# A change to a kernel

A Trainium2 kernel in Tile. Each change is traced through the code before it is run; then its result is given, and at the end why.

## The inputs

From the reference program:

~~~python
D_MODEL = 2048
BATCH = 1
SEQ = 512
DEPTH = 1
N_META = 16
CONV_W = D_MODEL // 2
N_CONV_GROUPS = 16
CONV_K = 3
RWKV_W = D_MODEL // 2
HEAD_N = 64
N_RWKV_HEADS = RWKV_W // HEAD_N
DECAY_LORA = 96
AAA_LORA = 96
GATE_LORA = 256
D_FF = 5632
FFN_K = 3
RMS_EPS = 1e-6
GN_EPS = 64e-5
DECAY_SCALE = math.exp(-0.5)
CONV_COLS = 3 * CONV_W
RWKV_COLS = 3 * RWKV_W + DECAY_LORA + AAA_LORA + GATE_LORA
IN_COLS = CONV_COLS + RWKV_COLS
kernel_name = "hymba_conv_rwkv7_hybrid_layer"
_drawn_inputs = setup_inputs
def setup_inputs(seed: int = 0) -> dict:
    key = jax.random.key(seed)
    ks = jax.random.split(key, 24)
    f32 = jnp.float32
    nrm = lambda k, shape, s: jax.random.normal(k, shape, f32) * s
    d = D_MODEL
    return {
        "x": nrm(ks[0], (BATCH, SEQ, d), 1.0),
        "meta_tokens": nrm(ks[1], (N_META, d), 1.0),
        "g_pre_mix": 1.0 + nrm(ks[2], (d,), 0.05),
        "w_in": nrm(ks[3], (d, IN_COLS), d ** -0.5),
        "conv_w": nrm(ks[4], (CONV_K, CONV_W), CONV_K ** -0.5),
        "mu_rwkv": jax.random.uniform(ks[5], (RWKV_COLS,), f32, 0.1, 0.9),
        "w_decay_up": nrm(ks[6], (DECAY_LORA, RWKV_W), 0.1 * DECAY_LORA ** -0.5),
        "w0": nrm(ks[7], (RWKV_W,), 0.5) - 0.5,
        "a_up": nrm(ks[8], (AAA_LORA, RWKV_W), 0.1 * AAA_LORA ** -0.5),
        "a0": nrm(ks[9], (RWKV_W,), 0.1),
        "g_up": nrm(ks[10], (GATE_LORA, RWKV_W), GATE_LORA ** -0.5),
        "k_k": 0.85 + nrm(ks[11], (RWKV_W,), 0.05),
        "k_a": 1.0 + nrm(ks[12], (RWKV_W,), 0.05),
        "r_k": nrm(ks[13], (N_RWKV_HEADS, HEAD_N), 0.1),
        "ln_x_w": 1.0 + nrm(ks[14], (RWKV_W,), 0.05),
        "ln_x_b": nrm(ks[15], (RWKV_W,), 0.02),
        "w_out": nrm(ks[16], (CONV_W + RWKV_W, d), (CONV_W + RWKV_W) ** -0.5),
        "g_post_mix": 1.0 + nrm(ks[17], (d,), 0.05),
        "g_pre_ffn": 1.0 + nrm(ks[18], (d,), 0.05),
        "w_gate_up": nrm(ks[19], (d, 2 * D_FF), d ** -0.5),
        "conv_ffn": nrm(ks[20], (FFN_K, D_FF), FFN_K ** -0.5),
        "w_down": nrm(ks[21], (D_FF, d), D_FF ** -0.5),
        "g_post_ffn": 1.0 + nrm(ks[22], (d,), 0.05),
    }
def setup_inputs(seed=0):
    import zlib
    import numpy as np
    out = dict(_drawn_inputs(seed))
    spreads = {}
    factors = {'w_decay_up': 8.0,
     'a_up': 3.415,
     'a0': 2.672,
     'k_k': 8.0,
     'ln_x_w': 3.116,
     'ln_x_b': 7.673}
    for name, (base, spread) in spreads.items():
        noise = np.random.default_rng([zlib.crc32(name.encode()), seed]).standard_normal(out[name].shape)
        drawn = base * np.exp(spread * noise) if base else spread * noise
        out[name] = __import__('jax').numpy.asarray(drawn.astype(out[name].dtype))
    for name, factor in factors.items():
        out[name] = (out[name] * factor).astype(out[name].dtype)
    return out
~~~

## The kernel

This version passes the check below.

~~~python
import math
import concourse.bass as bass
import concourse.tile as tile
from concourse import mybir
F32 = mybir.dt.float32
F32R = mybir.dt.float32r
AF = mybir.ActivationFunctionType
ALU = mybir.AluOpType
AX = mybir.AxisListType
PSUM = bass.MemoryType.PSUM
DRAM = bass.MemoryType.DRAM
D = 2048
SEQ = 512
META = 16
L = SEQ + META
KT = D // 128
CW = 1024
NP = 8
C = 32
NC = 17
LP = NC * C
T0 = META - 2
TY = L - T0
FF = 5632
NF = FF // 128
GF = 4
NG = NF // GF
EPS = 1e-6
GN_EPS = 64e-5
DS = math.exp(-0.5)
def mark(n):
    pass
COLS = {}
NCOL = 0
for _n, _w in (("g_pre", KT), ("mu", 28), ("w0", NP), ("a0", NP), ("k_k", NP), ("k_a", NP), ("r_k", NP),
               ("lnw", NP), ("lnb", NP), ("conv_w", 3 * NP), ("g_post", KT), ("g_ffn", KT),
               ("conv_ffn", 3 * NF), ("g_post_ffn", KT)):
    COLS[_n] = NCOL
    NCOL += _w
T_WD, T_AD, T_GD, T_K, T_R, T_V, T_CC, T_CH, T_CB = 0, 1, 2, 4, 12, 20, 28, 36, 44
NT_IN = 52
KORD = (0, 1, 2, 3, 4, 5, 6, 8, 9, 10, 11, 12, 13, 14, 15, 7)
HP = 2000
D1, D2, D3 = 1.3, 1.3, 1.3
LAG, LATE, RELAX = 8, 6, 0
XB, N1, N2, N3, N4 = 6, 10, 5, 12, 5
PD1, PD2, PD3 = 3.0, 17.0, 2.0
ND, SD, ID, FC, LD, PO = 8.0, 12.0, 50.0, 0.66, 4.5, 4.0
def hymba(tc, I, out, ysp=None):
    nc = tc.nc
    V, S, G, PE, SP = nc.vector, nc.scalar, nc.gpsimd, nc.tensor, nc.sync
    from contextlib import ExitStack
    ctx = ExitStack()
    cp = ctx.enter_context(tc.tile_pool(name="cp", bufs=1))
    ap = ctx.enter_context(tc.tile_pool(name="ap", bufs=1))
    wp = ctx.enter_context(tc.tile_pool(name="wp", bufs=2))
    mp = ctx.enter_context(tc.tile_pool(name="mp", bufs=2, space=PSUM))
    dp = ctx.enter_context(tc.tile_pool(name="dp", bufs=1, space=DRAM))
    par = cp.tile([128, NCOL], F32, name="par")
    SP.dma_start(par, I["par"])
    cst = cp.tile([128, 256 + 64 + 32 + LP], F32, name="cst")
    z0 = cp.tile([128, 1], F32, name="z0")
    V.memset(z0, 0.0)
    S.activation(out=z0, in_=z0, func=AF.Copy, scale=1.0)
    ones = cst[:, 0:128]
    blk = cst[:, 128:256]
    gmask = cst[:, 256:320]
    amask = cst[:, 320:352]
    smask = cst[:, 352:352 + LP]
    omu = cp.tile([128, 28 + NP], F32, name="omu")
    V.tensor_scalar(out=omu[:, :28], in0=par[:, COLS["mu"]:COLS["mu"] + 28], scalar1=-1.0, scalar2=1.0,
                    op0=ALU.mult, op1=ALU.add)
    V.tensor_scalar(out=omu[:, 28:], in0=par[:, COLS["k_a"]:COLS["k_a"] + NP], scalar1=-1.0, scalar2=1.0,
                    op0=ALU.mult, op1=ALU.add)
    def pc(n, i):
        return par[:, COLS[n] + i:COLS[n] + i + 1]
    if ysp is None:
        ysp = dp.tile([KT, 128, TY], F32, name="ysp")
    def wload(src, into=None):
        raw = wp.tile([128, 512], F32, name="raw", bufs=4)
        SP.dma_start(raw, src)
        hi, lo = into or (wp.tile([128, 512], F32R, name="whi"), wp.tile([128, 512], F32R, name="wlo"))
        S.copy(hi, raw)
        V.tensor_tensor(out=lo, in0=raw, in1=hi.bitcast(F32), op=ALU.subtract)
        return hi, lo
    def gemm(src, mov, spans, first=None, into=None, kept=None):
        for ku in range(KT // 4):
            if kept is not None:
                hi, lo = kept[ku]
            else:
                hi, lo = wload(src[ku], into and into[ku]) if ku or first is None else first
            for k4 in range(4):
                k = ku * 4 + k4
                ws = slice(k4 * 128, k4 * 128 + 128)
                xh, xl = mov[k]
                for pi, (w, x) in enumerate(((hi, xh), (hi, xl), (lo, xh))):
                    for o, a, b in spans:
                        PE.matmul(o, w[:, ws], x[:, a:b], start=(k == 0 and pi == 0),
                                  stop=(k == KT - 1 and pi == 2))
                yield
    def run(g):
        for _ in g:
            pass
    def split(x, hi, lo, scale=None):
        if scale is None:
            S.copy(hi, x)
            V.tensor_tensor(out=lo, in0=x, in1=hi.bitcast(F32), op=ALU.subtract)
        else:
            S.activation(out=hi, in_=x, func=AF.Copy, scale=scale)
            V.scalar_tensor_tensor(out=lo, in0=x, scalar=scale, in1=hi.bitcast(F32), op0=ALU.mult, op1=ALU.subtract)
    def a_tiles(k, n):
        hi = ap.tile([128, L], F32R, name=f"ahi{k}")
        lo = ap.tile([128, L], F32R, name=f"alo{k}")
        return hi[:, :n], lo[:, :n]
    def rsqrt_guess(m, r, q):
        S.activation(out=r, in_=m, func=AF.Abs_reciprocal_sqrt)
        S.activation(out=q, in_=r, func=AF.Square)
        V.tensor_tensor(out=q, in0=m, in1=q, op=ALU.mult)
    def rms(ss, r, m, q, psp, tag, pb=2):
        n = r.shape[-1]
        ps = psp.tile([128, 512], F32, name="psn", tag=tag, bufs=pb)[:, :n]
        for i, x in enumerate(ss):
            PE.matmul(ps, ones, x, start=(i == 0), stop=(i == len(ss) - 1))
        V.tensor_scalar(out=m, in0=ps, scalar1=1.0 / D, scalar2=EPS, op0=ALU.mult, op1=ALU.add)
        rsqrt_guess(m, r, q)
        V.tensor_scalar(out=q, in0=q, scalar1=-0.5, scalar2=1.5, op0=ALU.mult, op1=ALU.add)
        V.tensor_tensor(out=r, in0=r, in1=q, op=ALU.mult)
    HL = ((0, 264), (264, 528))
    HY = ((0, 258), (258, TY))
    with tc.tile_pool(name="p1", bufs=1) as p1, tc.tile_pool(name="aux", bufs=2, space=PSUM) as aux, \
            tc.tile_pool(name="st", bufs=2, space=PSUM) as stp, tc.manual_schedule(engines={mybir.EngineType.PE}):
        SUV = []
        for i in range(3):
            t = p1.tile([128, 2, 2, 64], F32, name=f"SUV{i}")
            G.memset(t, 0.0)
            SUV.append(t)
        AT = p1.tile([128, 2, NC, C], F32, name="AT")
        xs = []
        ss = []
        for k in range(KT):
            xr = p1.tile([128, LP], F32, name="krv"[k % 3], bufs=2)[:, :L]
            SP.dma_start(xr, I["xT"][k])
            if k == 2:
                SP.dma_start(cst, I["cst"])
            if k == 0:
                first = wload(I["w_in"][0][0])
            hi, lo = a_tiles(k, L)
            split(xr, hi, lo, pc("g_pre", k))
            xs.append((hi, lo))
            sq = p1.tile([128, LP], F32, name=("sg", "al", "t1", "t2", "t3", "Pi")[k if k < 2 else 2 + k % 4])[:, :L]
            S.activation(out=sq, in_=xr, func=AF.Square)
            if k < 2:
                ss.append(sq)
            else:
                (G, V)[k % 2].tensor_tensor(out=ss[k % 2], in0=ss[k % 2], in1=sq, op=ALU.add)
        norm1 = []
        def inproj(t, halves, into=None):
            ps = mp.tile([128, 2, 512], F32, name="mps")
            yield from gemm(I["w_in"][t], xs, [(ps[:, i, :b - a], a, b) for i, (a, b) in enumerate(halves)],
                            first if t == 0 else None, into)
            return ps
        def evac(ps, t0, o, halves):
            rstd = norm1[0]
            if halves[0][1] - halves[0][0] == halves[1][1] - halves[1][0]:
                n = halves[0][1] - halves[0][0]
                a = halves[0][0]
                V.tensor_tensor(out=o[:, a - t0:a - t0 + 2 * n].rearrange("p (a b) -> p a b", a=2),
                                in0=ps[:, :, :n], in1=rstd[:, a:a + 2 * n].rearrange("p (a b) -> p a b", a=2),
                                op=ALU.mult)
            else:
                for i, (a, b) in enumerate(halves):
                    V.tensor_tensor(out=o[:, a - t0:b - t0], in0=ps[:, i, :b - a], in1=rstd[:, a:b], op=ALU.mult)
        def shift(ps, mi, o):
            z = p1.tile([128, L], F32, name="z", bufs=2)
            evac(ps, 0, z, HL)
            zm = p1.tile([128, L + 1], F32, name="zm")
            G.memset(zm[:, 0:1], 0.0)
            S.activation(out=zm[:, 1:], in_=z, func=AF.Copy, scale=pc("mu", mi))
            V.scalar_tensor_tensor(out=o, in0=z, scalar=omu[:, mi:mi + 1], in1=zm[:, :L], op0=ALU.mult, op1=ALU.add)
        def shifted(t, o):
            shift((yield from inproj(t, HL)), t, o)
        def auxmm(terms, a, b):
            ps = aux.tile([128, 512], F32, name="aux")
            for i, (w, x) in enumerate(terms):
                PE.matmul(ps[:, :b - a], w, x[:, a:b], start=(i == 0), stop=(i == len(terms) - 1))
            return ps[:, :b - a]
        wa = p1.tile([128, 2, L], F32, name="tt")
        gd = p1.tile([128, 2, L], F32, name="bb")
        def lora_in(t):
            if t == T_WD:
                wad = p1.tile([128, 2, 2, NC, 64], F32R, name="XR", bufs=2).rearrange("p a b c d -> p (a b c d)")
                wd, ad = inproj(t, HL), inproj(T_AD, HL, [
                    (wad[:, 1024 * i:1024 * i + 512], wad[:, 1024 * i + 512:1024 * i + 1024]) for i in range(KT // 4)])
                for _ in range(KT):
                    next(wd)
                    yield
                    if _ >= LAG:
                        next(ad)
                        yield
                for _ in range(max(0, LAG - LATE)):
                    next(ad)
                    yield
                ps0 = yield from wd
                rstd = p1.tile([128, L], F32, name="rstd")
                m, q = p1.tile([128, LP], F32, name="t1"), p1.tile([128, LP], F32, name="t2")
                for a, b in HL:
                    rms([x[:, a:b] for x in ss], rstd[:, a:b], m[:, a:b], q[:, a:b], aux, "aux")
                norm1.append(rstd)
                shift(ps0, t, wa[:, 0])
                S.activation(out=wa[:, 0], in_=wa[:, 0], func=AF.Tanh)
                shift((yield from ad), T_AD, wa[:, 1])
            else:
                o = gd[:, t - T_GD]
                yield from shifted(t, o)
                S.activation(out=o, in_=o, func=AF.Sigmoid)
        lsp = [[dp.tile([128, L], F32, name=f"l{n}{P}") for n in range(4)] for P in range(NP)]
        def lora(P, n):
            lw = p1.tile([128, L], F32, name="lw")[:, :256]
            if n < 2:
                SP.dma_start(lw[:, :128], I["lora"][P, :, 128 * n:128 * n + 128])
            else:
                SP.dma_start(lw, I["lora"][P, :, 256:])
            o = p1.tile([128, L], F32, name="lo")
            for a, b in HL:
                if n < 2:
                    ps = auxmm([(lw[:, :128], wa[:, n])], a, b)
                    S.activation(out=o[:, a:b], in_=ps, func=AF.Sigmoid, bias=pc(("w0", "a0")[n], P))
                else:
                    ps = auxmm([(lw[:, :128], gd[:, 0]), (lw[:, 128:], gd[:, 1])], a, b)
                    S.copy(o[:, a:b], ps)
            SP.dma_start(lsp[P][n], o)
            yield (0.9 if n < 2 else 1.8), LD
        def chunked(x):
            return x.rearrange("p (c s) -> p c s", s=C)
        st = {}
        def rkv(P):
            for nm, T in (("k", T_K), ("r", T_R), ("v", T_V)):
                o = p1.tile([128, LP], F32, name=nm, bufs=2)
                G.memset(o[:, L:], 0.0)
                yield from shifted(T + P, o[:, :L])
                st[nm, P] = o
        def prep(P):
            s, p = P // 2, P % 2
            if p == 0:
                st["s", s] = (p1.tile([128, 2, 2, NC, 64], F32, name="XR", bufs=2),
                              p1.tile([128, 2, NC], F32, name="PC", bufs=2))
            XR, PC = st["s", s]
            k, r, v = st.pop(("k", P)), st.pop(("r", P)), st.pop(("v", P))
            sg = p1.tile([128, LP], F32, name="sg")
            G.memset(sg[:, L:], 0.0)
            SP.dma_start(sg[:, :L], lsp[P][0])
            al = p1.tile([128, LP], F32, name="al")
            G.memset(al[:, L:], 0.0)
            SP.dma_start(al[:, :L], lsp[P][1])
            cs = sg
            V.tensor_tensor_scan(out=cs, data0=smask, data1=sg, initial=0.0, op0=ALU.mult, op1=ALU.add)
            Pp = p1.tile([128, NC, C + 1], F32, name="PP")
            G.memset(Pp[:, :, 0:1], 1.0)
            S.activation(out=Pp[:, :, 1:], in_=chunked(cs), func=AF.Exp, scale=-DS)
            G.tensor_scalar(out=PC[:, p], in0=Pp[:, :, C], scalar1=1.0, scalar2=None, op0=ALU.mult)
            Pi = p1.tile([128, LP], F32, name="Pi")
            S.activation(out=Pi, in_=cs, func=AF.Exp, scale=DS)
            kk = p1.tile([128, LP], F32, name="kk")
            S.activation(out=kk, in_=k, func=AF.Copy, scale=pc("k_k", P))
            t1 = p1.tile([128, LP], F32, name="t1")
            t2 = p1.tile([128, LP], F32, name="t2")
            S.activation(out=t1, in_=kk, func=AF.Square)
            t3 = p1.tile([128, LP], F32, name="t3")
            yield 0, PD1
            for a, b in HL:
                ps = auxmm([(blk, t1)], a, b)
                V.tensor_scalar(out=t2[:, a:b], in0=ps, scalar1=1e-24, scalar2=None, op0=ALU.max)
            yield 0.9, PD2
            rsqrt_guess(t2[:, :L], t3[:, :L], t1[:, :L])
            V.scalar_tensor_tensor(out=t3[:, :L], in0=kk[:, :L], scalar=-0.5, in1=t3[:, :L], op0=ALU.mult,
                                   op1=ALU.mult)
            V.scalar_tensor_tensor(out=kk[:, :L], in0=t1[:, :L], scalar=-3.0, in1=t3[:, :L], op0=ALU.add,
                                   op1=ALU.mult)
            for h in range(2):
                q = slice(64 * h, 64 * h + 64)
                V.scalar_tensor_tensor(out=XR[q, h, p, :, :C], in0=chunked(kk[q]), scalar=-1.0,
                                       in1=Pp[q, :, :C], op0=ALU.mult, op1=ALU.mult)
                G.tensor_tensor(out=XR[q, h, p, :, C:], in0=chunked(r[q]), in1=Pp[q, :, 1:], op=ALU.mult)
            bk = p1.tile([128, NC, 64], F32, name="bk")
            G.tensor_tensor(out=kk, in0=kk, in1=al, op=ALU.mult)
            V.tensor_tensor(out=bk[:, :, C:], in0=chunked(kk), in1=chunked(Pi), op=ALU.mult)
            G.tensor_scalar(out=al, in0=al, scalar1=pc("k_a", P), scalar2=omu[:, 28 + P:29 + P], op0=ALU.mult,
                            op1=ALU.add)
            G.tensor_tensor(out=k, in0=k, in1=al, op=ALU.mult)
            V.tensor_tensor(out=bk[:, :, :C], in0=chunked(k), in1=chunked(Pi), op=ALU.mult)
            for c0 in range(0, NC, 8):
                n = min(8, NC - c0)
                ps = aux.tile([128, 8, 64], F32, name="aux")
                for c in range(c0, c0 + n):
                    for h in range(2):
                        q = slice(64 * h, 64 * h + 64)
                        o = slice(64 - 64 * h, 128 - 64 * h)
                        PE.matmul(ps[o, c - c0], bk[q, c], XR[q, h, p, c], start=True, stop=True)
                for h in range(2):
                    o = slice(96 - 64 * h, 128 - 64 * h)
                    V.tensor_tensor(out=AT[32 - 32 * h:64 - 32 * h, p, c0:c0 + n], in0=ps[o, :n, :C],
                                    in1=amask[o].unsqueeze(1).to_broadcast([32, n, C]), op=ALU.mult)
                    o = slice(64 - 64 * h, 128 - 64 * h)
                    V.tensor_tensor(out=XR[o, h, p, c0:c0 + n], in0=ps[o, :n],
                                    in1=gmask[o].unsqueeze(1).to_broadcast([64, n, 64]), op=ALU.mult)
                yield 0.05 * n * 2, PD3
            for h in range(2):
                q = slice(64 * h, 64 * h + 64)
                G.tensor_tensor(out=XR[q, h, p, 1:], in0=XR[q, h, p, 1:],
                                in1=PC[q, p, :NC - 1].unsqueeze(2).to_broadcast([64, NC - 1, 64]), op=ALU.mult)
            V.scalar_tensor_tensor(out=t1, in0=r, scalar=pc("r_k", P), in1=k, op0=ALU.mult, op1=ALU.mult)
            b_ = p1.tile([128, L], F32, name="lo")
            for a, b in HL:
                ps = auxmm([(blk, t1)], a, b)
                V.tensor_tensor(out=b_[:, a:b], in0=ps, in1=v[:, a:b], op=ALU.mult)
            SP.dma_start(lsp[P][3], b_)
            bt = p1.tile([128, NC, 2, C], F32, name="bt", bufs=2)
            V.transpose(bt.rearrange("p c j s -> p (c j s)"), bk.rearrange("p c j -> p (c j)"))
            vt = p1.tile([128, LP], F32, name="vt", bufs=2)
            V.transpose(vt, v)
            st["m", P] = bt, vt
            yield 0.9, 0
        CH = ((0, 9), (9, NC))
        def moves(s):
            BK = [p1.tile([128, 2, 9 - i, 64], F32, name=f"BK{i}") for i in range(2)]
            VT = [p1.tile([128, 9 - i, 64], F32, name=f"VT{i}") for i in range(2)]
            for i, (c0, c1) in enumerate(CH):
                for p in range(2):
                    bt, vt = st["m", 2 * s + p]
                    for q in range(4):
                        h, f = q // 2, (q % 2) * 32
                        r = slice(32 * q, 32 * q + 32)
                        for j in range(2):
                            o = 64 - 64 * h + 32 * j
                            S.copy(BK[i][o:o + 32, p, :c1 - c0, f:f + 32], bt[r, c0:c1, j])
                        o = 64 - 64 * h + 32 * p
                        S.copy(VT[i][o:o + 32, :c1 - c0, f:f + 32], chunked(vt[r])[:, c0:c1])
            return BK, VT
        def inverse(s):
            d1 = dp.tile([4 * NC, C, C], F32, name="d1", bufs=2)
            d2 = dp.tile([4 * NC, C, C], F32, name="d2", bufs=2)
            NQ = 4 * NC
            for h in range(2):
                SP.dma_start(d1[h * 2 * NC:(h + 1) * 2 * NC].rearrange("q s t -> s q t"),
                 AT[32 - 32 * h:64 - 32 * h].rearrange("s p c t -> s (p c) t"))
            bb = p1.tile([128, C, C], F32, name="bb")
            SP.dma_start(bb[:NQ], d1)
            tt = p1.tile([128, C, C], F32, name="tt")
            tm = p1.tile([128, (C - 1) * (C - 1)], F32, name="tm")
            G.memset(tt[:NQ], 0.0)
            G.memset(tt[:NQ].rearrange("q s c -> q (s c)")[:, 0:C * C:C + 1], 1.0)
            for j in range(C - 2, -1, -1):
                n = C - 1 - j
                m = tm[:NQ, :n * n].rearrange("q (c j) -> q c j", c=n)
                V.tensor_tensor(out=m, in0=tt[:NQ, j + 1:, j + 1:].rearrange("q j c -> q c j"),
                                in1=bb[:NQ, j, j + 1:].unsqueeze(1).to_broadcast([NQ, n, n]), op=ALU.mult)
                V.tensor_reduce(out=tt[:NQ, j, j + 1:], in_=m, axis=AX.X, op=ALU.add)
            SP.dma_start(d2, tt[:NQ])
            st["d2", s] = d2
            yield 0, ID
        def scan(s):
            XR, PC = st.pop(("s", s))
            BK, VT = moves(s)
            d2 = st.pop(("d2", s))
            for h in range(2):
                SP.dma_start(AT[96 - 32 * h:128 - 32 * h].rearrange("s p c t -> s (p c) t"),
                             d2[h * 2 * NC:(h + 1) * 2 * NC].rearrange("q s t -> s q t"))
            yield 0, SD
            yt = [p1.tile([128, L], F32, name="yt", bufs=4) for p in range(2)]
            for c in range(NC):
                cur, nxt = SUV[c % 3], SUV[(c + 1) % 3]
                for h in range(2):
                    o = 64 - 64 * h
                    for p in range(2):
                        G.tensor_scalar(out=cur[o:o + 32, h, p], in0=VT[c // 9][o + 32 * p:o + 32 * p + 32, c % 9], scalar1=1.0,
                                        scalar2=None, op0=ALU.mult)
                    if c == 0:
                        G.memset(cur[64 * h:64 * h + 64, h], 0.0)
                x0p = stp.tile([128, 2, 64], F32, name="st")
                for p in range(2):
                    for h in range(2):
                        PE.matmul(x0p[96 - 32 * h:128 - 32 * h, p], XR[:, h, p, c, :C], cur[:, h, p], start=True,
                                  stop=True)
                x0 = p1.tile([128, 2, 64], F32, name="x0", bufs=2)
                V.tensor_copy(x0[64:], x0p[64:])
                yield 0.2, D1
                up = stp.tile([128, 2, 64], F32, name="st")
                for p in range(2):
                    for h in range(2):
                        i = slice(96 - 32 * h, 128 - 32 * h)
                        PE.matmul(up[96 - 64 * h:128 - 64 * h, p], AT[i, p, c], x0[i, p], start=True, stop=True)
                S.copy(cur[96:128, 0], up[96:128])
                V.tensor_copy(cur[32:64, 1], up[32:64])
                yield 0.2, D2
                if c < NC - 1:
                    sp = stp.tile([128, 2, 64], F32, name="st")
                    for h in range(2):
                        q = slice(64 * h, 64 * h + 64)
                        o = slice(64 - 64 * h, 128 - 64 * h)
                        if c:
                            if not h:
                                s0 = p1.tile([128, 2, 64], F32, name="s0", bufs=2)
                            G.tensor_tensor(out=s0[q], in0=cur[q, h],
                                            in1=PC[q, :, c - 1].unsqueeze(2).to_broadcast([64, 2, 64]), op=ALU.mult)
                        for p in range(2):
                            PE.matmul(sp[q, p], BK[c // 9][o, p, c % 9], cur[o, h, p], start=True, stop=True)
                    for h in range(2):
                        q = slice(64 * h, 64 * h + 64)
                        if c:
                            V.tensor_tensor(out=nxt[q, h], in0=sp[q], in1=s0[q], op=ALU.add)
                        else:
                            V.tensor_copy(nxt[q, h], sp[q])
                yp = stp.tile([128, 2, C], F32, name="st")
                for p in range(2):
                    for h in range(2):
                        q = slice(64 * h, 64 * h + 64)
                        PE.matmul(yp[q, p], cur[:, h, p], XR[:, h, p, c, C:], start=True, stop=True)
                n = min(C, L - c * C)
                for p in range(2):
                    S.copy(yt[p][:, c * C:c * C + n], yp[:, p, :n])
                yield 0.75, D3
            for p in range(2):
                st["y", 2 * s + p] = yt[p]
        def norm(s):
            for p in range(2):
                P = 2 * s + p
                y = st.pop(("y", P))
                yc = p1.tile([128, LP], F32, name="sg")[:, :L]
                t1 = p1.tile([128, LP], F32, name="t1")
                t2 = p1.tile([128, LP], F32, name="t2")
                for a, b in HL:
                    ps = auxmm([(blk, y)], a, b)
                    V.scalar_tensor_tensor(out=yc[:, a:b], in0=ps, scalar=-1.0 / 64, in1=y[:, a:b], op0=ALU.mult,
                                           op1=ALU.add)
                S.activation(out=t1[:, :L], in_=yc, func=AF.Square)
                yield 0.9, ND
                t3 = p1.tile([128, LP], F32, name="t3")
                for a, b in HL:
                    ps = auxmm([(blk, t1)], a, b)
                    V.tensor_scalar(out=t2[:, a:b], in0=ps, scalar1=1.0 / 64, scalar2=GN_EPS, op0=ALU.mult,
                                    op1=ALU.add)
                yield 0.9, ND
                rsqrt_guess(t2[:, :L], t3[:, :L], t1[:, :L])
                V.scalar_tensor_tensor(out=t3[:, :L], in0=yc, scalar=-0.5, in1=t3[:, :L], op0=ALU.mult,
                                       op1=ALU.mult)
                V.scalar_tensor_tensor(out=yc, in0=t1[:, :L], scalar=-3.0, in1=t3[:, :L], op0=ALU.add, op1=ALU.mult)
                bv = p1.tile([128, L], F32, name="lw")
                SP.dma_start(bv, lsp[P][3])
                V.scalar_tensor_tensor(out=yc, in0=yc, scalar=pc("lnw", P), in1=bv, op0=ALU.mult,
                                       op1=ALU.add)
                g = p1.tile([128, L], F32, name="lw")
                SP.dma_start(g, lsp[P][2])
                if s < 3:
                    V.scalar_tensor_tensor(out=yc, in0=yc, scalar=pc("lnb", P), in1=g, op0=ALU.add, op1=ALU.mult)
                    SP.dma_start(ysp[NP + P], yc[:, T0:])
                else:
                    o = p1.tile([128, LP], F32, name="k", bufs=2)[:, T0:L]
                    V.scalar_tensor_tensor(out=o, in0=yc[:, T0:], scalar=pc("lnb", P), in1=g[:, T0:], op0=ALU.add,
                                           op1=ALU.mult)
                    ylast[NP + P] = o
        ylast = {}
        HC = ((T0 - 2, T0 - 2 + 258), (T0 + 256, L))
        def conv(j):
            zc = p1.tile([128, TY + 2], F32, name="zm")
            evac((yield from inproj(T_CC + j, HC)), T0 - 2, zc, HC)
            zh = p1.tile([128, TY + 2], F32, name="z", bufs=2)
            evac((yield from inproj(T_CH + j, HC)), T0 - 2, zh, HC)
            G.tensor_tensor(out=zc, in0=zc, in1=zh, op=ALU.mult)
            HB = ((T0, T0 + 258), (T0 + 258, L))
            ps = yield from inproj(T_CB + j, HB)
            u = p1.tile([128, TY], F32, name="lo")
            S.activation(out=u, in_=zc[:, 0:TY], func=AF.Copy, scale=pc("conv_w", j))
            for i in (1, 2):
                V.scalar_tensor_tensor(out=u, in0=zc[:, i:i + TY], scalar=pc("conv_w", i * NP + j), in1=u,
                                       op0=ALU.mult, op1=ALU.add)
            zb = p1.tile([128, TY], F32, name="z", bufs=2)
            evac(ps, T0, zb, HB)
            G.tensor_tensor(out=u, in0=u, in1=zb, op=ALU.mult)
            if j < NP - 1:
                SP.dma_start(ysp[j], u)
            else:
                ylast[j] = u
        done = {}
        lora_at = 0.0
        tasks = []
        def task(name, gen, after, rank):
            tasks.append([rank, name, gen, after, 0.0])
        for P in range(NP):
            s, p = P // 2, P % 2
            for n in range(3):
                task(("lora", P, n), lora(P, n), ([("lorain", 0)] if n < 2 else [("lorain", 2), ("lorain", 3)]), 3 + P / 10 + 2 * (n == 2))
            task(("prep", P), prep(P), [("rkv", P), ("lora", P, 0), ("lora", P, 1)] + ([("prep", P - 1)] if P else [])
                 + (([("begun", "inv", s - 1)] if RELAX else [("inv", s - 1)]) if s else []) + ([("scan", s - 2)] if s > 1 else [])
                 + ([("begun", "scan", s - 1)] if s and p else []), 1)
            if p:
                task(("inv", s), inverse(s), [("prep", P)] + [("lora", i, n) for i in range(NP) for n in range(3)], 0)
                task(("scan", s), scan(s), [("inv", s)] + ([("scan", s - 1)] + ([("norm", s - 2)] if s > 1 else []) if s else []), 0)
                task(("norm", s), norm(s), [("scan", s)], 2)
        rq = [(("rkv", P), rkv(P), [("prep", P - 2)] if P > 1 else []) for P in range(NP)]
        lq = [(("lorain", t), lora_in(t), []) for t in (0, 2, 3)]
        rq = lq[:1] + rq[:1] + lq[1:] + rq[1:]
        cq = [(("conv", j), conv(j), []) for j in range(NP)]
        fills = [rq, cq]
        now = 0.0
        cur = None
        held = None
        while tasks or any(fills) or cur:
            ready = [t for t in tasks if all(a in done for a in t[3])]
            for t in ready:
                t[4] = max([t[4]] + [done[a] for a in t[3]] + [lora_at] * (t[1][0] == "lora"))
            go = [t for t in ready if t[4] <= now and (t[1][0] not in ("prep", "norm") or held in (None, t[1]))]
            if go:
                t = min(go, key=lambda t: t[0])
                mark("%s%d" % t[1][:2])
                done[("begun",) + t[1]] = now
                if t[1][0] in ("prep", "norm"):
                    held = t[1]
                try:
                    with tc.high_priority(offset=HP):
                        cost, delay = next(t[2])
                    now += cost
                    t[4] = now + delay
                    if t[1][0] == "lora":
                        lora_at = t[4]
                except StopIteration:
                    tasks.remove(t)
                    done[t[1]] = now
                    if held == t[1]:
                        held = None
                continue
            if cur is None:
                for q in fills:
                    if q and all(a in done for a in q[0][2]):
                        cur = q.pop(0)
                        break
            if cur is None:
                now = max(now + 0.1, min(t[4] for t in ready))
                continue
            mark("%s%s" % (cur[0] + ("",))[:2])
            try:
                next(cur[1])
                now += FC
            except StopIteration:
                done[cur[0]] = now + PO
                cur = None
        mark("out")
        ys = []
        for i, k in enumerate(KORD):
            if k in ylast:
                yr = ylast[k]
            else:
                yr = p1.tile([128, LP], F32, name="rv"[i % 2], bufs=2)[:, :TY]
                SP.dma_start(yr, ysp[k])
            hi, lo = a_tiles(i, TY)
            split(yr, hi, lo)
            ys.append((hi, lo))
    with tc.tile_pool(name="p2", bufs=2) as p2, tc.tile_pool(name="ps2", bufs=1, space=PSUM) as ps2:
        h = p2.tile([128, KT, TY], F32, name="h", bufs=1)
        def squares(ss, x, m):
            n = x.shape[-1]
            sq = ss if m == 0 else p2.tile([128, TY], F32, name="sq")[:, :n]
            S.activation(out=sq, in_=x, func=AF.Square)
            if m:
                G.tensor_tensor(out=ss, in0=ss, in1=sq, op=ALU.add)
        def halves(name):
            return [p2.tile([128, b - a], F32, name=f"{name}{i}", bufs=1) for i, (a, b) in enumerate(HY)]
        def rms2(ss, r):
            n = r.shape[-1]
            m, q = (p2.tile([128, TY], F32, name="ta")[:, :n] for _ in range(2))
            rms([ss], r, m, q, ps2, "u")
        ss, r1, ss2, r2 = halves("ss"), halves("ra"), halves("sb"), halves("rb")
        hs = [a_tiles(m, TY) for m in range(KT)]
        def mixed(ps, m, i):
            a, b = HY[i]
            squares(ss[i], ps[:, i, :b - a], m)
            S.activation(out=h[:, m, a:b], in_=ps[:, i, :b - a], func=AF.Copy, scale=pc("g_post", m))
        def residual(i):
            a, b = HY[i]
            for m in range(KT):
                xr = p2.tile([128, 264], F32, name="xr", bufs=XB)[:, :b - a]
                SP.dma_start(xr, I["xT"][m, :, T0 + a:T0 + b])
                V.tensor_tensor(out=h[:, m, a:b], in0=h[:, m, a:b], in1=r1[i], op=ALU.mult)
                G.tensor_tensor(out=h[:, m, a:b], in0=h[:, m, a:b], in1=xr, op=ALU.add)
                split(h[:, m, a:b], hs[m][0][:, a:b], hs[m][1][:, a:b], pc("g_ffn", m))
            for m in range(KT):
                squares(ss2[i], h[:, m, a:b], m)
        def half(ps, i):
            a, b = HY[i]
            return [(ps[:, i, :b - a], a, b)]
        for m in range(KT - 2):
            ps = mp.tile([128, 2, 512], F32, name="mps")
            run(gemm(I["w_out"][m], ys, [half(ps, i)[0] for i in range(2)]))
            for i in range(2):
                mixed(ps, m, i)
        acc = p2.tile([128, KT, SEQ], F32R, name="acc", bufs=1)
        with tc.manual_schedule(engines={mybir.EngineType.PE}):
            last = []
            for m in range(KT - 2, KT):
                keep = [tuple(acc[:, ((m - KT + 2) * 4 + ku) * 2 + j] for j in range(2)) for ku in range(KT // 4)]
                ps = mp.tile([128, 2, 512], F32, name="mps")
                run(gemm(I["w_out"][m], ys, half(ps, 0), into=keep))
                mixed(ps, m, 0)
                last.append((ps, keep))
            n = 0
            for m, (ps, keep) in zip(range(KT - 2, KT), last):
                for _ in gemm(None, ys, half(ps, 1), kept=keep):
                    n += 1
                    if n == N1:
                        rms2(ss[0], r1[0])
                        residual(0)
                mixed(ps, m, 1)
            mark('ffn')
            ps = mp.tile([128, 2, 512], F32, name="mps")
            pu = ps2.tile([128, 512], F32, name="u", bufs=2)
            keep = [[(p2.tile([128, SEQ], F32R, name="hhi", bufs=8), p2.tile([128, SEQ], F32R, name="hlo", bufs=8))
                     for _ in range(KT // 4)] for _ in range(2)]
            for i, ((a, b), (c, d)) in enumerate(zip(HY, ((2, 258), (258, TY)))):
                gg = gemm(I["w_gate"][0], hs, half(ps, i), **{("into", "kept")[i]: keep[0]})
                gu = gemm(I["w_up"][0], hs, [(pu[:, c - 2:d - 2], c, d)], **{("into", "kept")[i]: keep[1]})
                for n, _ in enumerate(zip(gg, gu)):
                    if i == 0 and n == N2:
                        rms2(ss[1], r1[1])
                        residual(1)
                    if i == 1 and n == N3:
                        rms2(ss2[0], r2[0])
                run(gu)
        f0 = ps, pu
        hid = {}
        def gateup(f):
            if f:
                ps = mp.tile([128, 2, 512], F32, name="mps")
                pu = ps2.tile([128, 512], F32, name="u", bufs=2)
                run(gemm(I["w_gate"][f], hs, [half(ps, i)[0] for i in range(2)]))
            else:
                ps, pu = f0
                rms2(ss2[1], r2[1])
            zg = p2.tile([128, TY], F32, name="ta")
            for i, (a, b) in enumerate(HY):
                V.tensor_tensor(out=zg[:, a:b], in0=ps[:, i, :b - a], in1=r2[i], op=ALU.mult)
            u = p2.tile([128, SEQ], F32, name="sq")
            S.activation(out=u, in_=zg[:, 0:SEQ], func=AF.Copy, scale=pc("conv_ffn", f))
            for i in (1, 2):
                V.scalar_tensor_tensor(out=u, in0=zg[:, i:i + SEQ], scalar=pc("conv_ffn", i * NF + f), in1=u,
                                       op0=ALU.mult, op1=ALU.add)
            S.activation(out=u, in_=u, func=AF.Silu)
            for i, (a, b) in enumerate(((2, 258), (258, TY))):
                G.tensor_tensor(out=u[:, a - 2:b - 2], in0=u[:, a - 2:b - 2], in1=r2[i][:, 2 - 2 * i:], op=ALU.mult)
            if f:
                run(gemm(I["w_up"][f], hs, [(pu, 2, TY)]))
            V.tensor_tensor(out=u, in0=u, in1=pu, op=ALU.mult)
            hi = p2.tile([128, SEQ], F32R, name="hhi", bufs=8)
            lo = p2.tile([128, SEQ], F32R, name="hlo", bufs=8)
            split(u, hi, lo)
            hid[f] = (hi, lo)
        acc = p2.tile([128, KT, SEQ], F32, name="acc", bufs=1)
        def down(g, a, b, after, keep=None, kept=None):
            for m in range(KT):
                hi, lo = kept[m] if kept else wload(I["w_down"][g, m], keep and keep[m])
                pd = ps2.tile([128, 512], F32, name="d", bufs=2)[:, :b - a]
                for i in range(GF):
                    xh, xl = hid[g * GF + i]
                    ws = slice(i * 128, i * 128 + 128)
                    for pi, (w, x) in enumerate(((hi, xh), (hi, xl), (lo, xh))):
                        PE.matmul(pd, w[:, ws], x[:, a:b], start=(i == 0 and pi == 0), stop=(i == GF - 1 and pi == 2))
                if g == 0:
                    S.copy(acc[:, m, a:b], pd)
                else:
                    V.tensor_tensor(out=acc[:, m, a:b], in0=acc[:, m, a:b], in1=pd, op=ALU.add)
                after(m)
        for g in range(NG):
            for i in range(GF):
                gateup(g * GF + i)
            if g:
                down(g - 1, 0, SEQ, lambda m: None)
        mark('fin')
        HS = SEQ // 2
        keep = [a_tiles(m, SEQ) for m in range(KT)]
        ss3, r3 = halves("ss"), halves("ra")
        def square(i):
            a, b = i * HS, i * HS + HS
            def f(m):
                squares(ss3[i][:, :HS], acc[:, m, a:b], m)
                S.activation(out=acc[:, m, a:b], in_=acc[:, m, a:b], func=AF.Copy, scale=pc("g_post_ffn", m))
            return f
        def finish(i, m, n):
            a, b = i * HS, i * HS + HS
            o = acc[:, m:m + n, a:b]
            V.tensor_tensor(out=o, in0=o, in1=r3[i][:, :HS].unsqueeze(1).to_broadcast([128, n, HS]), op=ALU.mult)
            e = G if i and m % 8 == 6 else V
            e.tensor_tensor(out=o, in0=o, in1=h[:, m:m + n, 2 + a:2 + b], op=ALU.add)
        def store(i, m, n):
            a, b = i * HS, i * HS + HS
            SP.dma_start(out[m:m + n, :, a:b].rearrange("m p t -> p m t"), acc[:, m:m + n, a:b])
        with tc.manual_schedule(engines={mybir.EngineType.PE}):
            down(NG - 1, 0, HS, square(0), keep=keep)
            second = square(1)
            def after(m):
                second(m)
                if m == N4:
                    rms2(ss3[0][:, :HS], r3[0][:, :HS])
                if N4 < m <= N4 + 8:
                    finish(0, 2 * (m - N4 - 1), 2)
                    if (m - N4) % 2 == 0:
                        store(0, 2 * (m - N4 - 2), 4)
            down(NG - 1, HS, SEQ, after, kept=keep)
            rms2(ss3[1][:, :HS], r3[1][:, :HS])
            for m in range(0, KT, 2):
                finish(1, m, 2)
                store(1, m, 2)
    ctx.close()
def layout(np, inp):
    A = {k: np.asarray(v) for k, v in inp.items()}
    r = {}
    x = np.concatenate([A["meta_tokens"], A["x"][0]], axis=0)
    r["xT"] = x.T.reshape(KT, 128, L)
    def tiles(w):
        k, n = w.shape
        return w.reshape(k // 512, 4, 128, n // 128, 128).transpose(3, 0, 2, 1, 4).reshape(n // 128, k // 512, 128, 512)
    w = A["w_in"]
    o = 3 * CW
    def pad(a, n):
        return np.concatenate([a, np.zeros(a.shape[:-1] + (n - a.shape[-1],), a.dtype)], axis=-1)
    o3 = o + 3 * CW
    cols = [pad(w[:, o3:o3 + 96], 128), pad(w[:, o3 + 96:o3 + 192], 128), w[:, o3 + 192:o3 + 448],
            w[:, o + CW:o + 2 * CW], w[:, o:o + CW], w[:, o + 2 * CW:o + 3 * CW],
            w[:, CW:2 * CW], w[:, 2 * CW:3 * CW], w[:, :CW]]
    r["w_in"] = tiles(np.concatenate(cols, axis=1))
    r["w_out"] = tiles(A["w_out"].reshape(KT, 128, D)[list(KORD)].reshape(D, D))
    r["w_gate"] = tiles(A["w_gate_up"][:, :FF])
    r["w_up"] = tiles(A["w_gate_up"][:, FF:])
    r["w_down"] = A["w_down"].reshape(NG, GF, 128, KT, 128).transpose(0, 3, 2, 1, 4).reshape(NG, KT, 128, 512)
    def up(w):
        w = w.reshape(-1, NP, 128).transpose(1, 0, 2)
        return np.concatenate([w, np.zeros((NP, 128 - w.shape[1], 128), w.dtype)], axis=1)
    gup = A["g_up"].reshape(2, 128, NP, 128).transpose(2, 1, 0, 3).reshape(NP, 128, 256)
    r["lora"] = np.concatenate([up(A["w_decay_up"]), up(A["a_up"]), gup], axis=2)
    def col(v):
        return v.reshape(-1, 128).T
    mu = A["mu_rwkv"]
    mo = 3 * CW
    mus = [pad(mu[mo:mo + 96], 128), pad(mu[mo + 96:mo + 192], 128), mu[mo + 192:],
           mu[CW:2 * CW], mu[:CW], mu[2 * CW:3 * CW]]
    r["par"] = np.concatenate([col(v) for v in (
        A["g_pre_mix"], np.concatenate(mus), A["w0"], A["a0"], A["k_k"], A["k_a"], A["r_k"].reshape(-1), A["ln_x_w"],
        A["ln_x_b"], A["conv_w"].reshape(-1), A["g_post_mix"], A["g_pre_ffn"], A["conv_ffn"].reshape(-1),
        A["g_post_ffn"])], axis=1)
    f = np.float32
    pi = np.arange(128)[:, None]
    s = pi % 32
    t = np.arange(32)[None, :]
    isk = (pi // 32) % 2 == 0
    gm = np.concatenate([((s < t) & isk), s <= t], axis=1)
    am = s < t
    blk = (pi // 64) == (np.arange(128)[None, :] // 64)
    sm = np.broadcast_to((np.arange(LP) % C != 0)[None, :], (128, LP))
    r["cst"] = np.concatenate([np.ones((128, 128)), blk, gm, am, sm], axis=1).astype(f)
    return {k: np.ascontiguousarray(v) for k, v in r.items()}
def kernel(**inputs):
    import numpy as np
    import concourse.bacc as bacc
    from concourse.bass_utils import run_bass_kernel_spmd
    arrays = layout(np, inputs)
    nc = bacc.Bacc("TRN2", target_bir_lowering=False, num_devices=1, dynamic_dma_scratch_size=1024)
    I = {k: nc.dram_tensor(k + "_dram", v.shape, mybir.dt.from_np(v.dtype), kind="ExternalInput").ap()
         for k, v in arrays.items()}
    out = nc.dram_tensor("out_dram", (KT, 128, SEQ), F32, kind="ExternalOutput").ap()
    with tile.TileContext(nc, schedule_with_timeline_sim=True) as tc:
        hymba(tc, I, out)
    r = run_bass_kernel_spmd(nc, [{k + "_dram": v for k, v in arrays.items()}], core_ids=[0])
    got = np.asarray(r.results[0]["out_dram"])
    return np.ascontiguousarray(got.reshape(D, SEQ).T)[None]
~~~

## The check

Each version is built for the chip and then run in the instruction-level simulator with its race detector on. The run must end, and the outputs must be finite and agree with the reference within bounds. A version can fail by a data race, a semaphore race, a deadlock, NaN or inf, wrong values, a read of memory that it has not written, or a refusal by the build. The simulator fills memory that was never written with NaN and refuses most reads of bytes that still belong to an earlier tile. Tile gives a tile its slot at its first write; tiles of one tag take their slots in the order in which the code first writes them, while other ready work may be reordered; a deadlock over slots is found when the kernel is built.

## Change 1, to the kernel above

~~~diff
--- before.py
+++ after.py
@@ -582,11 +582,15 @@
                 V.tensor_tensor(out=h[:, m, a:b], in0=h[:, m, a:b], in1=r1[i], op=ALU.mult)
                 G.tensor_tensor(out=h[:, m, a:b], in0=h[:, m, a:b], in1=xr, op=ALU.add)
                 split(h[:, m, a:b], hs[m][0][:, a:b], hs[m][1][:, a:b], pc("g_ffn", m))
-            for m in range(KT):
-                squares(ss2[i], h[:, m, a:b], m)
+                yield
         def half(ps, i):
             a, b = HY[i]
             return [(ps[:, i, :b - a], a, b)]
+        def ups():
+            return mp.tile([128, 2, 512], F32, name="mps"), ps2.tile([128, 512], F32, name="u", bufs=2)
+        def products(f, ps, pu):
+            yield from gemm(I["w_gate"][f], hs, [half(ps, i)[0] for i in range(2)])
+            yield from gemm(I["w_up"][f], hs, [(pu, 2, TY)])
         for m in range(KT - 2):
             ps = mp.tile([128, 2, 512], F32, name="mps")
             run(gemm(I["w_out"][m], ys, [half(ps, i)[0] for i in range(2)]))
@@ -602,38 +606,45 @@
                 mixed(ps, m, 0)
                 last.append((ps, keep))
             n = 0
+            res = iter(())
             for m, (ps, keep) in zip(range(KT - 2, KT), last):
                 for _ in gemm(None, ys, half(ps, 1), kept=keep):
                     n += 1
                     if n == N1:
                         rms2(ss[0], r1[0])
-                        residual(0)
+                        res = residual(0)
+                    if n % 2 == 0:
+                        next(res, None)
                 mixed(ps, m, 1)
+            run(res)
             mark('ffn')
-            ps = mp.tile([128, 2, 512], F32, name="mps")
-            pu = ps2.tile([128, 512], F32, name="u", bufs=2)
+            f0 = ups()
             keep = [[(p2.tile([128, SEQ], F32R, name="hhi", bufs=8), p2.tile([128, SEQ], F32R, name="hlo", bufs=8))
                      for _ in range(KT // 4)] for _ in range(2)]
+            res = iter(())
             for i, ((a, b), (c, d)) in enumerate(zip(HY, ((2, 258), (258, TY)))):
-                gg = gemm(I["w_gate"][0], hs, half(ps, i), **{("into", "kept")[i]: keep[0]})
-                gu = gemm(I["w_up"][0], hs, [(pu[:, c - 2:d - 2], c, d)], **{("into", "kept")[i]: keep[1]})
+                gg = gemm(I["w_gate"][0], hs, half(f0[0], i), **{("into", "kept")[i]: keep[0]})
+                gu = gemm(I["w_up"][0], hs, [(f0[1][:, c - 2:d - 2], c, d)], **{("into", "kept")[i]: keep[1]})
                 for n, _ in enumerate(zip(gg, gu)):
                     if i == 0 and n == N2:
                         rms2(ss[1], r1[1])
-                        residual(1)
-                    if i == 1 and n == N3:
-                        rms2(ss2[0], r2[0])
+                        res = residual(1)
+                    next(res, None)
                 run(gu)
-        f0 = ps, pu
+                run(res)
+            f1 = ups()
+            for n, _ in enumerate(products(1, *f1)):
+                if n < 2 * KT:
+                    i, m = n // KT, n % KT
+                    a, b = HY[i]
+                    squares(ss2[i], h[:, m, a:b], m)
+            for i in range(2):
+                rms2(ss2[i], r2[i])
         hid = {}
         def gateup(f):
-            if f:
-                ps = mp.tile([128, 2, 512], F32, name="mps")
-                pu = ps2.tile([128, 512], F32, name="u", bufs=2)
-                run(gemm(I["w_gate"][f], hs, [half(ps, i)[0] for i in range(2)]))
-            else:
-                ps, pu = f0
-                rms2(ss2[1], r2[1])
+            ps, pu = f0 if f == 0 else f1 if f == 1 else ups()
+            if f > 1:
+                run(products(f, ps, pu))
             zg = p2.tile([128, TY], F32, name="ta")
             for i, (a, b) in enumerate(HY):
                 V.tensor_tensor(out=zg[:, a:b], in0=ps[:, i, :b - a], in1=r2[i], op=ALU.mult)
@@ -645,8 +656,6 @@
             S.activation(out=u, in_=u, func=AF.Silu)
             for i, (a, b) in enumerate(((2, 258), (258, TY))):
                 G.tensor_tensor(out=u[:, a - 2:b - 2], in0=u[:, a - 2:b - 2], in1=r2[i][:, 2 - 2 * i:], op=ALU.mult)
-            if f:
-                run(gemm(I["w_up"][f], hs, [(pu, 2, TY)]))
             V.tensor_tensor(out=u, in0=u, in1=pu, op=ALU.mult)
             hi = p2.tile([128, SEQ], F32R, name="hhi", bufs=8)
             lo = p2.tile([128, SEQ], F32R, name="hlo", bufs=8)
~~~

### Trace

1. The diff in order.
- `residual(i)`: it loses its 16 `squares(ss2[i], ...)` and becomes a generator with one `yield` per m. Touches `h`, `hs` (tags `ahi{k}`/`alo{k}`) and `xr`.
- `ups()`: one `mps` tile (`mp`) and one `u` tile (`ps2`, bufs=2).
- `products(f, ps, pu)`: the gate gemm, then the up gemm, as one generator.
- Last two `w_out` columns: `residual(0)` is stepped on even n, then finished by `run(res)`.
- f = 0: tiles come from `ups()`; `residual(1)` is stepped once per trip; `rms2(ss2[0], r2[0])` is gone from here.
- New: `f1 = ups()`, `products(1, *f1)` with the squares, then `rms2` for both `ss2` halves.
- `gateup`: f 0 and 1 take ready tiles, f > 1 runs `products` at its start; the old `rms2(ss2[1], r2[1])` and the late up gemm are gone.

2. Trips of `residual(0)`. Each kept gemm yields 16 times, so n runs 1..32. At n = 10 = N1, `rms2(ss[0], r1[0])` is traced and `res` is made; 10 is even, so m = 0 is traced at once. Even n from 10 to 32 give 12 steps, m = 0..11, and `run(res)` does m = 12..15. Before n = 10, `next(res, None)` meets `iter(())` and returns None. All sixteen halves are traced before the ffn gemm reads them.

3. Could `hs` overwrite `ys` while the PE still reads it? Both use tags `ahi{k}` and `alo{k}` with bufs=1. The write of `hs[0]` is traced at n = 10, while `ys[0]` is read again at n = 17. The slot of `hs[0]` therefore comes only after the last PE read of `ys[0]`. Those PE reads need `ys` and `keep` but nothing from `hs`, so there is no cycle. The remaining evacuation by `mixed(ps, m, 1)` does not need `hs` either.

4. Trips of `residual(1)`. The zip gives n = 0..15. At n = 10 it starts and steps through n = 15, which is m = 0..5. `zip` asks `gg` first on the seventeenth attempt, so `gu` has its sixteenth yield done and `run(gu)` ends it. `run(res)` stands inside the `for i` loop and traces m = 6..15 before i = 1 reads columns 258 to 514 of `hs`. That order holds.

5. Are the squares complete? `products(1, ...)` yields 16 + 16 = 32 times, n = 0..31. n = 0 gives i = 0, m = 0, which writes `ss2[0]`; n = 15 gives i = 0, m = 15; n = 16 gives i = 1, m = 0; n = 31 gives i = 1, m = 15. All 32 squares are traced before `rms2(ss2[i], r2[i])`, and they read `h` after both residuals. No value is missing here.

6. Weight buffers. `keep` takes 4 + 4 `hhi` tiles and as many `hlo` tiles, equal to bufs=8. `products(1)` passes neither `into` nor `kept`, so it takes `whi`/`wlo` from `wp`. The next `hhi` is in `gateup(0)`, after the kept tiles have had their last read.

7. PSUM slots of tag `u`. The users are `pu` from `ups()` and the `psn` tile in `rms`, taken as `psp.tile([128, 512], F32, name="psn", tag=tag, bufs=pb)` with `psp = ps2`, `tag = "u"`, `pb = 2`. The two slots of `u` serve both kinds. PSUM offers no spare: `mp` is 2 × 2 banks, `u` 2, `d` 2, which is all 8.
- f = 0, first up matmul: `pu0` takes slot A.
- i = 0, n = 10: `rms2(ss[1], r1[1])` takes slot B; its one reader, the `V.tensor_scalar` into `m`, frees it.
- `products(1)`, first up matmul at k = 0: `pu1` takes slot B.
- `rms2(ss2[0], r2[0])`: `psn` needs a `u` slot, while A holds `pu0` and B holds `pu1`.

8. Can slot A be released first? The last reader of `pu0` is `V.tensor_tensor(out=u, in0=u, in1=pu, op=ALU.mult)` in `gateup(0)`. Its `u` descends from `zg`, made by `V.tensor_tensor(out=zg[:, a:b], in0=ps[:, i, :b - a], in1=r2[i], ...)`. It therefore needs `r2[0]`, and `r2[0]` is what the waiting `rms2` must write, out of its `psn`. The chain closes: `psn` waits for `pu0`, `pu0` for `r2[0]`, `r2[0]` for `psn`.

9. Can slot B be released first? The reader of `pu1` is the same multiplication in `gateup(1)`, with `u` also computed from `r2`. It needs the same two values.

10. Could the scheduler place `psn` ahead of `pu1`? Tiles of one tag are first written in code order, and `pu1` is first written in `products(1, *f1)`, before both `rms2` calls. The PE is also under `tc.manual_schedule(engines={mybir.EngineType.PE})` there, so the ones matmul of `rms` stays behind the products. In the old code only `pu0` was live when `rms2(ss2[0], r2[0])` and `rms2(ss2[1], r2[1])` were traced, leaving the other slot free; the second long-lived tile removes that margin.

11. The `mps` tag in the same stretch. Its two slots hold the gate results of f = 0 and f = 1. No third `mps` is needed before `gateup(2)`, so this tag alone does not block. Tag `ta` (bufs=2) gives two tiles per `rms2`, freed by its own chain, and it adds no cycle of its own.

12. Weighing. The generators, indices, squares and the `hs` slots all hold. The `u` tag needs three live tiles with two slots, and each holder waits for the value that the third would produce. This is independent of timing and comes out when slots are allotted in the build, before any value is computed. The forecast is a deadlock found by the build.

Verdict before the run: it deadlocks (chance of passing: 3 in 100).

### Result

The version deadlocked.

~~~text
DeadlockException: Deadlock detected!
Tile psn_14020 (needed by I-14021, InstMatmult from kernel.py::123) is waiting for a slot of tag 'u' of pool 'ps2' (bufs=2); all of that tag's slots are held by u_13385, u_13733.
Tile mps_14070 (needed by I-14078, InstMatmult from kernel.py::98) is waiting for a slot of tag 'mps' (without tag= or offset=, a tile's tag is its name) of pool 'mp' (bufs=2); all of that tag's slots are held by mps_13384, mps_13732.
Tile whi_14134 (needed by I-14136, InstTensorCopy from kernel.py::83) is waiting for a slot of tag 'whi' (without tag= or offset=, a tile's tag is its name) of pool 'wp' (bufs=2); all of that tag's slots are held by whi_14074, whi_14104.
Tile raw_14228 (needed by I-14229, InstDMACopy from kernel.py::81) is waiting for a slot of tag 'raw' (without tag= or offset=, a tile's tag is its name) of pool 'wp' (bufs=4); all of that tag's slots are held by raw_14132, raw_14162, raw_14192, raw_14210.
If the tiles on a line above must be live at the same time, raise bufs= for their tag or give some of them another tag.
  line 776, in kernel: with tile.TileContext(nc, schedule_with_timeline_sim=True) as tc:
~~~

## Trying a fix

Steps 7 to 10 found this fault: `psn_14020` is the tile of `rms2(ss2[0], r2[0])`, and `u_13385` and `u_13733` are `pu0` and `pu1`. The norms need a bank outside tag `u`; `d` has two, idle until `down(0)`, so the early products stay.

~~~diff
--- before.py
+++ after.py
@@ -565,8 +565,8 @@
         def halves(name):
             return [p2.tile([128, b - a], F32, name=f"{name}{i}", bufs=1) for i, (a, b) in enumerate(HY)]
-        def rms2(ss, r):
+        def rms2(ss, r, tag="u"):
             n = r.shape[-1]
             m, q = (p2.tile([128, TY], F32, name="ta")[:, :n] for _ in range(2))
-            rms([ss], r, m, q, ps2, "u")
+            rms([ss], r, m, q, ps2, tag)
         ss, r1, ss2, r2 = halves("ss"), halves("ra"), halves("sb"), halves("rb")
         hs = [a_tiles(m, TY) for m in range(KT)]
@@ -640,5 +640,5 @@
                     squares(ss2[i], h[:, m, a:b], m)
             for i in range(2):
-                rms2(ss2[i], r2[i])
+                rms2(ss2[i], r2[i], "d")
         hid = {}
         def gateup(f):
~~~

Both `psn` tiles find a free `d` slot, and each is released by its `V.tensor_scalar`, so `r2` can be written and `gateup(0)` and `gateup(1)` can release `u` and `mps`. The waits for `whi` and `raw` follow from `mps` and should vanish. PSUM stays at 4 + 2 + 2 = 8 banks, since `psn` and `pd` have one shape and bufs=2. A later fault hidden by the build stop is the remaining risk, judged small. Chance of passing: 91 in 100.

The patched version passed the check.

The build now orders the whole kernel and the check passes, so the two `d` slots are enough and nothing else was hidden behind the deadlock; the patched version was not run on a chip. The patch cures the fault: it breaks the cycle and gives up no part of the change. Its two `psn` tiles now share slots with the first `pd` tiles of `down`. The other `rms2` calls keep tag `u` and need no mending, since none of them finds both slots held by tiles that wait for its result: at `rms2(ss[1], r1[1])` the tile `pu0` does wait for `r1[1]`, through `hs`, but it holds only one of the two slots.

## Why change 1 failed

The deciding rule, from the description of the check and the message, is that a tile gets a slot only when one of its tag is free or a holder has been released. Before the change `f1` did not exist at this point. With `pu0` alone live, the second `u` slot served each `psn` in turn.

On a chip. The build stops while the instructions are being ordered, so no program exists and nothing reaches a chip.

The trace in hindsight. The forecast was right. Steps 7 to 9 decided it: two long-lived `u` tiles, a third request, and `r2[0]` needed by both holders. Step 10 closed the reordering question.

Steps 4 and 7 misread `N2`: the line `XB, N1, N2, N3, N4 = 6, 10, 5, 12, 5` makes it 5, not 10. So `rms2(ss[1], r1[1])` and `residual(1)` start at n = 5, the trips n = 5 to 15 trace m = 0..10 in 11 steps, and `run(res)` traces m = 11..15. The forecast does not turn on this: `run(res)` still ends before i = 1, and that `psn` is still traced, and can be released, ahead of `products(1)`.

Step 11 agrees with the message: its `mps` line shows both slots held by the tiles of f = 0 and f = 1, a wait that follows from the `u` cycle.

The patched version leaves the residual stepping, the `hs`/`ys` slots and the 32 squares untouched, so its pass bears out, for the check, the orders that steps 2 to 6 conclude, though not the trip numbers of step 4. It moves only the two `psn` tiles of the `ss2` norms to another tag, which bears out the cycle of step 8.

To carry over. When a matmul group is moved ahead of a statistic that its evacuation needs, count the live PSUM tiles of the tag the statistic's own matmul uses, including temporaries hidden in a helper such as `rms`, and check whether any holder can be released without that statistic.
